# A change to a kernel

A Trainium2 kernel in Tile. Each change is traced through the code before it is run; then its result is given, and at the end why.

## The inputs

From the reference program:

~~~python
D_MODEL = 1024
BATCH = 1
SEQ = 512
DEPTH = 1
GRID_W = 64
CTX_LEN = 256
MLA_HEADS = 8
QK_NOPE = 64
QK_ROPE = 32
QK_HEAD = QK_NOPE + QK_ROPE
V_HEAD = 64
Q_LORA = 256
KV_LORA = 128
AXIS_DIM = QK_ROPE // 2
ROPE_BASE = 10000.0
Q_BLOCK = 128
MLA_WIDTH = MLA_HEADS * V_HEAD
GMLP_GROUPS = 8
GMLP_GROUP_DIM = 64
GMLP_WIDTH = GMLP_GROUPS * GMLP_GROUP_DIM
CHUNK = 128
D_MIX = MLA_WIDTH + GMLP_WIDTH
KV_COLS = KV_LORA + QK_ROPE
Q_START = KV_COLS
U_START = KV_COLS + Q_LORA
V_START = U_START + GMLP_WIDTH
IN_COLS = V_START + GMLP_WIDTH
D_FF = 2816
N_MOD = 9
EPS = 1e-6
kernel_name = "hymba_mla_gmlp_macaron_dit_layer"
_drawn_inputs = setup_inputs
def setup_inputs(seed: int = 0) -> dict:
    key = jax.random.key(seed)
    ks = jax.random.split(key, 26)
    f32 = jnp.float32
    def dense(k, shape, fan_in, gain=1.0):
        return jax.random.normal(k, shape, f32) * (gain * fan_in ** -0.5)
    def gain_vec(k, shape):
        return 1.0 + 0.02 * jax.random.normal(k, shape, f32)
    L = DEPTH
    return {
        "x": jax.random.normal(ks[0], (BATCH, SEQ, D_MODEL), f32),
        "c": jax.random.normal(ks[1], (BATCH, D_MODEL), f32),
        "ctx": jax.random.normal(ks[2], (BATCH, CTX_LEN, D_MODEL), f32),
        "c_ctx": jax.random.normal(ks[3], (D_MODEL,), f32),
        "w_ada": dense(ks[4], (L, D_MODEL, N_MOD * D_MODEL), D_MODEL, 0.5),
        "b_ada": 0.02 * jax.random.normal(ks[5], (L, N_MOD * D_MODEL), f32),
        "norm1_w": gain_vec(ks[6], (L, D_MODEL)),
        "ffn1_w1": dense(ks[7], (L, D_MODEL, D_FF), D_MODEL),
        "ffn1_w3": dense(ks[8], (L, D_MODEL, D_FF), D_MODEL),
        "ffn1_w2": dense(ks[9], (L, D_FF, D_MODEL), D_FF),
        "norm2_w": gain_vec(ks[10], (L, D_MODEL)),
        "w_in": dense(ks[11], (L, D_MODEL, IN_COLS), D_MODEL),
        "q_a_norm_w": gain_vec(ks[12], (L, Q_LORA)),
        "w_uq": dense(ks[13], (L, Q_LORA, MLA_HEADS * QK_HEAD), Q_LORA),
        "kv_a_norm_w": gain_vec(ks[14], (L, KV_LORA)),
        "w_ukv": dense(ks[15], (L, KV_LORA, MLA_HEADS * (QK_NOPE + V_HEAD)), KV_LORA),
        "q_norm_w": gain_vec(ks[16], (L, QK_HEAD)),
        "k_norm_w": gain_vec(ks[17], (L, QK_HEAD)),
        "v_norm_w": gain_vec(ks[18], (L, GMLP_GROUPS, GMLP_GROUP_DIM)),
        "w_s": dense(ks[19], (L, GMLP_GROUPS, CHUNK, CHUNK), CHUNK),
        "b_s": gain_vec(ks[20], (L, GMLP_GROUPS, CHUNK)),
        "w_out": dense(ks[21], (L, D_MIX, D_MODEL), D_MIX),
        "norm3_w": gain_vec(ks[22], (L, D_MODEL)),
        "ffn2_w1": dense(ks[23], (L, D_MODEL, D_FF), D_MODEL),
        "ffn2_w3": dense(ks[24], (L, D_MODEL, D_FF), D_MODEL),
        "ffn2_w2": dense(ks[25], (L, D_FF, D_MODEL), D_FF),
    }
def setup_inputs(seed=0):
    import zlib
    import numpy as np
    out = dict(_drawn_inputs(seed))
    spreads = {}
    factors = {'ctx': 8.0,
     'c_ctx': 2.791,
     'b_ada': 2.837,
     'norm1_w': 8.0,
     'norm2_w': 8.0,
     'q_a_norm_w': 30.691,
     'w_uq': 2.962,
     'kv_a_norm_w': 35.809,
     'q_norm_w': 26.722,
     'k_norm_w': 30.375,
     'v_norm_w': 34.678,
     'b_s': 34.398,
     'norm3_w': 37.916}
    for name, (base, spread) in spreads.items():
        noise = np.random.default_rng([zlib.crc32(name.encode()), seed]).standard_normal(out[name].shape)
        drawn = base * np.exp(spread * noise) if base else spread * noise
        out[name] = __import__('jax').numpy.asarray(drawn.astype(out[name].dtype))
    for name, factor in factors.items():
        out[name] = (out[name] * factor).astype(out[name].dtype)
    return out
~~~

## The kernel

This version passes the check below. Parts that the changes do not touch are left out, as marked.

~~~python
from contextlib import ExitStack
import concourse.bass as bass
import concourse.tile as tile
from concourse import mybir
from concourse.masks import make_identity
# ... lines 6 to 11 stand in the diff
PSUM = bass.MemoryType.PSUM
P = 128
D = 1024
NK = D // P
FF = 2816
NF = FF // P
HEADS = 8
NOPE = 64
ROPE = 32
# ... lines 21 to 28 stand in the diff
NCOLS = 105
def bc(ap, shape):
    return ap.to_broadcast(shape)
class Halves:
    def __init__(self, tiles):
        self.tiles = tiles
# ... lines 35 to 37 left out
class Stream:
    def __init__(self, nc, raw_pool, op_pool, op_bufs, dram):
        self.nc, self.raw_pool, self.op_pool, self.op_bufs, self.dram = nc, raw_pool, op_pool, op_bufs, dram
        self.cur = (-1, None)
    def raw(self, src, i):
        t = self.raw_pool.tile([P, 2048], F32, tag="raw", name=f"raw_{self.nc.next_id()}")
        self.nc.sync.dma_start(t, src[i])
        return t
    def split(self, dst, src, eng=None):
        self.nc.scalar.copy(dst[0], src)
        (eng or self.nc.vector).tensor_sub(dst[1], src, dst[0].bitcast(F32))
        return dst
    def operand(self, src, eng=None, shape=None):
        o = [self.op_pool.tile([P, 512], F32R, tag=f"op{p}", bufs=self.op_bufs, name=f"op{p}_{self.nc.next_id()}") for p in "hl"]
        self.split(o if shape is None else [t.rearrange(shape[0], **shape[1]) for t in o], src, eng)
        return o
    def halves(self, src, eng=None):
        o = [self.operand(src[:, i * 512 : i * 512 + 512], eng) for i in range(2)]
        return Halves([t[0] for t in o]), Halves([t[1] for t in o])
    def unit(self, u, pool=None, tag=None):
        if self.cur[0] != u // 2:
            self.cur = (u // 2, self.raw(self.dram, u // 2))
        src = self.cur[1][:, (u % 2) * 1024 : (u % 2) * 1024 + 1024]
        if pool is None:
            return self.halves(src)
        return self.split([pool.tile([P, 1024], F32R, bufs=1, name=f"{tag}{p}") for p in "hl"], src)
def mm3(nc, out, lhs, rhs, first, last, more=False):
    lh, ll = lhs
    rh, rl = rhs
    nc.tensor.matmul(out, lh, rh, start=first, stop=False, skip_group_check=more)
    nc.tensor.matmul(out, lh, rl, start=False, stop=False, skip_group_check=more)
    nc.tensor.matmul(out, ll, rh, start=False, stop=last, skip_group_check=more)
@with_exitstack
def layer_kernel(ctx: ExitStack, tc: tile.TileContext, xT, cvec, wfirst, wst, wada, wuq, wkpe, cols, wrope, bs, rope, out):
    nc = tc.nc
# ... lines 73 to 81 stand in the diff
    def mm():
        return ps.tile([P, 512], F32, tag="mm", bufs=4, name=f"mm_{nc.next_id()}")
    def bigs(n):
        return [t[:, i, :] for t in [big() for _ in range(n // 2)] for i in range(2)]
# ... lines 86 to 103 left out
    lat = lambda t, k: two(t[:, k, :])[:, :, 0:256]
    cxt = lambda t, k: two(t[:, k, :])[:, :, 256:384]
    parts = ((lat, 512, 0), (cxt, 256, 1))
    def seg_of(g):
        return ((g * 384, 256, 0), (g * 384 + 256, 128, 1))
    hctx = ExitStack()
    with right():
# ... lines 111 to 126 stand in the diff
        nc.sync.dma_start(x[:, k : k + 2, :], xT[:, k : k + 2, :])
    warm = mm()
    for i in range(6):
        nc.tensor.matmul(two(warm[:, :256]), ones, ones2, start=True, stop=True)
    for i in range(4):
        pt = mm()
        nc.tensor.matmul(pt, ones[0:1, :], crow[:, i * 512 : i * 512 + 512], start=True, stop=True)
        nc.scalar.activation(cb[:, i // 2, (i % 2) * 512 : (i % 2) * 512 + 512], pt, AF.Silu)
    nc.vector.tensor_scalar_add(b1, col[:, COL_B : COL_B + 72], 1.0)
    def ada_dot(raw, half, c, which, pool_side=False):
        if pool_side:
            pj = sp.tile([P, D], F32, tag="pjunk", bufs=2, name=f"pjunk_{nc.next_id()}")
# ... lines 139 to 145 stand in the diff
        )
    kinds = [("s", 0), ("a", 0), ("g", 0), ("s", 1), ("a", 1), ("g", 1), ("s", 2), ("a", 2), ("g", 2)]
    def mod_final(j, cs, which):
        kind, i = kinds[j]
        sl = slice(j * NK + cs.start, j * NK + cs.stop)
        a_ = acc[which][:, sl]
        if kind == "s":
            nc.vector.tensor_add(mod_s[i][which][:, cs], a_, col[:, sl])
        elif kind == "a":
            t = fp.tile([P, NK], F32, tag="mt", name=f"mt_{nc.next_id()}")
            nw = (COL_N1, COL_N2, COL_N3)[i]
            nc.vector.tensor_add(t[:, cs], a_, b1[:, sl])
            nc.vector.tensor_mul(mod_a[i][which][:, cs], t[:, cs], col[:, nw + cs.start : nw + cs.stop])
        else:
            nc.vector.tensor_add(mod_g[i][which][:, cs], a_, col[:, sl])
            if i != 1:
                nc.vector.tensor_scalar_mul(mod_g[i][which][:, cs], mod_g[i][which][:, cs], 0.5)
    def ada_raw(i):
        r = st.raw(wada, i)
# ... lines 165 to 169 left out
        for which in range(2 if items[0][0] < 5 else 1):
            for j, d, half in items:
                ada_dot(r, half, j * NK + d, which, i < 8 and which == 1)
            if i < 8:
                for j, d, half in items:
                    mod_final(j, slice(d, d + 1), which)
            elif (i - 8) % 4 == 3:
                mod_final(items[0][0], slice(0, NK), which)
    def rstd_of(pool, ssq, n, bufs=2):
        t = lambda s, b: pool.tile([P, n], F32, tag=f"{s}{n}", bufs=b, name=f"{s}_{nc.next_id()}")
        v, r0, r = t("rv", 1), t("ri", 1), t("rstd", bufs)
        nc.scalar.activation(r0, ssq, AF.Abs_reciprocal_sqrt, bias=epsc, scale=1.0 / D)
        nc.scalar.activation(v, ssq, AF.Identity, bias=epsc, scale=1.0 / D)
# ... lines 183 to 186 left out
    def make_h(pool, k, r, segs, i, oh, ol, o0):
        n = sum(s[1] for s in segs)
        x0 = segs[0][0]
        xr = pool.tile([P, n], F32, tag="xr", name=f"xr_{nc.next_id()}")
        hf = pool.tile([P, n], F32, tag="hf", name=f"hf_{nc.next_id()}")
        nc.gpsimd.tensor_mul(xr[:, :n], x[:, k, x0 : x0 + n], r[:, :n])
        for s0, sn, which in segs:
            nc.scalar.activation(
                hf[:, s0 - x0 : s0 - x0 + sn], xr[:, s0 - x0 : s0 - x0 + sn], AF.Identity,
                bias=mod_s[i][which][:, k : k + 1], scale=mod_a[i][which][:, k : k + 1],
            )
# ... lines 198 to 205 stand in the diff
        nc.scalar.copy(gh, v)
        nc.vector.tensor_sub(gl, v, gh.bitcast(F32))
    def evac_x(pt, dt, segs, i):
# ... lines 209 to 214 left out
    def evac_lat(pt, dt, i):
        nc.vector.scalar_tensor_tensor(lat(x, dt), two(pt), mod_g[i][0][:, dt : dt + 1], lat(x, dt), ALU.mult, ALU.add)
    class SsqAcc:
        def __init__(self, pool, n):
            self.pool, self.n = pool, n
            self.acc = None
        def add(self, dt, x0):
            n = self.n
            first = self.acc is None
            sq = self.pool.tile([P, n], F32, tag="sqa" if first else "sq", name=f"sq_{nc.next_id()}")
            nc.scalar.activation(sq[:, :n], x[:, dt, x0 : x0 + n], AF.Square)
            if first:
                self.acc = sq
            else:
                nc.gpsimd.tensor_add(self.acc[:, :n], self.acc[:, :n], sq[:, :n])
        def done(self):
            pt = mm()
            tc.keep_in_program_order(nc.tensor.matmul(pt[:, : self.n], ones, self.acc[:, : self.n], start=True, stop=True))
            return rstd_of(self.pool, pt[:, : self.n], self.n)
    sacc = sp.tile([P, 768], F32, bufs=1, name="sacc")
    for k in range(NK):
        sq = sacc if k == 0 else sp.tile([P, 768], F32, tag="sqx", bufs=3, name=f"sq0_{k}")
# ... lines 237 to 239 left out
    pts = [mm(), mm()]
# ... lines 241 to 243 left out
    rs = [rstd_of(sp, pts[0], 512, 1)]
    pts1 = sp.tile([P, 256], F32, bufs=1, name="ssqx")
    nc.scalar.copy(pts1, pts[1][:, :256])
    def first_h(k, which):
        sel, n, _ = parts[which]
        xa = sp.tile([P, 512], F32, tag="sg", name=f"xa0_{which}_{k}")
# ... lines 250 to 252 left out
        nc.scalar.activation(sel(hh, k), v, AF.Identity, bias=s_)
        nc.vector.scalar_tensor_tensor(sel(hl, k), v, s_, sel(hh, k).bitcast(F32), ALU.add, ALU.subtract)
    pbs = bigs(4) + [mm() for _ in range(4)]
    for k in range(NK):
        ada_raw(k)
        rw = raws.tile([P, 2048], F32, tag="raw", name=f"raw0_{k}")[:, :1024]
        nc.sync.dma_start(rw, wfirst[k])
        uh, ul = st.halves(rw, nc.gpsimd if k < 2 else None)
        first_h(k, 0)
        if k == 1:
            rs.append(rstd_of(sp, pts1, 256, 1))
            nc.scalar.activation(epsc2, epsc, AF.Silu)
        for i, pb in enumerate(pbs):
            c = slice(i * P, i * P + P)
            mm3(nc, two(pb), (uh[:, c], ul[:, c]), (lat(hh, k), lat(hl, k)), k == 0, k == NK - 1)
    for k in range(NK):
        first_h(k, 1)
    sctx.close()
# ... lines 271 to 277 stand in the diff
            return two(t)[:, :, 0:256]
        if g == "ctx":
            return two(t)[:, :, 256:384]
        return t[:, g : g + n]
    def up_units(f, u0):
        return [st.unit(u0 + 2 * f + w) for w in range(2)]
    def up1(f, us, pool, h, groups, only=None, part=None):
        gh, gl = gt[f] if f in gt else g_tile(f, pool)
        pbs, banks = part or ({}, bigs(2 * len(groups)))
        for w in range(2) if only is None else (only,):
            uh, ul = us[w] if isinstance(us, list) else st.unit(us + 2 * f + w)
            for g, n in groups:
                pb = banks.pop(0)
                pbs[g, w] = pb
                o = two(pb[:, :n]) if isinstance(g, str) else pb[:, :n]
                for k in range(NK):
                    s = slice(k * P, k * P + P)
# ... lines 295 to 336 stand in the diff
    kp_raw = rr[:, 512:768].rearrange("p (k e) -> p k e", k=NK)
    nc.sync.dma_start(ropet, rope)
    nc.sync.dma_start(kp_raw, wkpe)
    nc.sync.dma_start(rr[:, 384:448], wrope.partition_broadcast(P))
    nc.vector.tensor_copy(kpw[:, :, 0:ROPE], kp_raw)
    nc.vector.tensor_sub(kpw[:, :, ROPE:], kp_raw, kpw[:, :, 0:ROPE].bitcast(F32))
    nc.vector.tensor_add(i2, ident[0:64, 0:32], ident[0:64, 32:64])
# ... lines 344 to 347 left out
    for w in range(2):
        nc.vector.tensor_mul(cosw[:, w], ropet[:, :, 0:ROPE], bc(wr[:, w : w + 1, :], [P, 6, ROPE]))
        for h in range(2):
            for a in range(2):
                nc.vector.tensor_mul(
# ... lines 353 to 372 stand in the diff
        uh, ul = unit
        for k in range(NK):
            s = slice(k * P, k * P + P)
            mm3(nc, pt[:, :n], (uh[:, s], ul[:, s]), (hh[:, k, g : g + n], hl[:, k, g : g + n]),
                k == 0, k == NK - 1)
    def in_mm(g, part, t):
        g0 = g * 384
        if part == 0:
            t.append(mm())
            proj(t[0], uck, g0, 384)
        elif part == 1:
            t.append(bigs(2))
            for F in range(2):
                proj(t[1][F], uq[F], g0, 256)
        else:
            t.append(mm())
            for k in range(NK):
                nc.tensor.matmul(t[2][0:64, :384], kpw[:, k, :], hh[:, k, g0 : g0 + 384], start=k == 0, stop=False)
                nc.tensor.matmul(t[2][0:64, :384], kpw[:, k, :], hl[:, k, g0 : g0 + 384], start=False, stop=k == NK - 1)
    inA, inB = [], []
    in_mm(0, 0, inA)
    rB = sB.done()
# ... lines 395 to 401 stand in the diff
    qn = qpool.tile([P, 4, HEADS, QH], F32, name="qn")
    mixh = qpool.tile([P, 4, 512], F32R, name="mixh")
    mixl = qpool.tile([P, 4, 512], F32R, name="mixl")
    p2ctx = ExitStack()
    p2 = p2ctx.enter_context(tc.tile_pool(name="p2", bufs=1))
# ... lines 407 to 409 left out
    kpe = p2.tile([P, 6, ROPE], F32, name="kpe")
    kr = p2.tile([P, 6, ROPE], F32, name="kr")
# ... lines 412 to 416 left out
    p1ctx = ExitStack()
    with right():
        p1 = p1ctx.enter_context(tc.tile_pool(name="p1", bufs=2))
    p1actx = ExitStack()
    with right():
        p1a = p1actx.enter_context(tc.tile_pool(name="p1a", bufs=1))
# ... lines 423 to 427 left out
    def in_evac(g, pk, pq, pe):
        g0 = g * 384
        c = slice(g0, g0 + 384)
# ... lines 431 to 433 left out
        sqk = p1.tile([P, 384], F32, tag="t3", name=f"sqk{g}")
        nc.scalar.activation(sqk, pk[:, :384], AF.Square)
        c = slice(g * 256, g * 256 + 256)
        sq2 = p1.tile([P, 2, 256], F32, tag="t3", name=f"sqq{g}")
# ... lines 438 to 454 left out
    def projL(pt, unit):
        uh, ul = unit
# ... lines 457 to 460 left out
        pt = mm()
# ... lines 462 to 471 left out
    wq_raw = raws.tile([P, 2048], F32, tag="raw", name="wq_raw")[:, :1536]
# ... lines 473 to 492 left out
    def q_tile(t):
        pb = big()
# ... lines 495 to 518 left out
    kb = p1.tile([P, 6, ROPE], F32, tag="tb", bufs=1, name="kb")
    nc.gpsimd.tensor_tensor(rk, vk, nhalf[:, :6], ALU.pow)
    nc.vector.tensor_mul(sv, vk, rk)
    rope_apply(nc.gpsimd, kr, kpe, 1, slice(0, 6), ka, kb, None)
    nc.vector.tensor_mul(ka, kpe, kpe)
    nc.vector.tensor_reduce(sske, ka, axis=AX.X, op=ALU.add)
    nc.vector.tensor_scalar(sske, sske, QH * EPS, 1.0 / QH, ALU.add, ALU.mult)
    nc.vector.tensor_mul(sske, sske, vk)
    def v_norm(j, gv):
        pt = mm()
        for t in range(4):
            nc.tensor.transpose(pt[:, t * P : t * P + P], gv[:, t * P : t * P + P], ident)
        sq = p1.tile([P, 512], F32, tag="t3", name=f"sqg{j}")
        nc.scalar.activation(sq, pt, AF.Square)
        m8 = p1.tile([P, 8], F32, tag="m8", name=f"m8g{j}")
        nc.vector.tensor_reduce(m8, sq.rearrange("p (h d) -> p h d", d=64), axis=AX.X, op=ALU.add)
        nc.vector.tensor_scalar(m8, m8, 1.0 / 64, EPS, ALU.mult, ALU.add)
        nc.gpsimd.tensor_tensor(m8, m8, nhalf, ALU.pow)
        vn = p1.tile([P, 512], F32, tag="gv", name=f"vn{j}")
        nc.vector.tensor_mul(vn.rearrange("p (h d) -> p h d", d=64), pt.rearrange("p (h d) -> p h d", d=64),
                             bc(m8.unsqueeze(2), [P, 8, 64]))
        nc.scalar.copy(mixh[:, j, :], vn)
        nc.vector.tensor_sub(mixl[:, j, :], vn, mixh[:, j, :].bitcast(F32))
    p1actx.close()
    p3ctx = ExitStack()
    p3 = p3ctx.enter_context(tc.tile_pool(name="p3", bufs=2))
# ... lines 545 to 548 left out
    for j in range(4):
        pt = mm()
        projL(pt, st.unit(U_IN + 7 + j))
        gv = p1.tile([P, 512], F32, tag="gv", name=f"gv{j}")
        nc.scalar.activation(gv, pt, AF.Gelu_apprx_tanh)
        if prev:
            v_norm(*prev)
        prev = (j, gv)
    wkv = st.unit(U_KV, p3, "wkv")
# ... lines 558 to 563 stand in the diff
        kp = kctx.enter_context(tc.tile_pool(name="kpool", bufs=1))
    kn = kp.tile([P, 6, HEADS, QH], F32, name="kn")
    vv = kp.tile([P, 6, HEADS, P], F32R, name="vv")
    def k_tile(t):
        pb = big()
        s = slice(t * P, t * P + P)
        for n in range(2):
            m = slice(n * 512, n * 512 + 512)
            mm3(nc, pb[:, n, :], (ckvh[:, s], ckvl[:, s]), (wkv[0][:, m], wkv[1][:, m]), True, True)
        sq = p3.tile([P, 512], F32, tag="sqk", name=f"sqkt{t}")
        nc.scalar.activation(sq, pb[:, 0, :], AF.Square)
        m8 = p3.tile([P, HEADS], F32, tag="m8", name=f"m8k{t}")
        nc.vector.tensor_reduce(m8, sq.rearrange("p (h d) -> p h d", d=NOPE), axis=AX.X, op=ALU.add)
# ... lines 577 to 580 left out
        nc.vector.tensor_mul(kn[:, t, :, 0:NOPE], pb[:, 0, :].rearrange("p (h d) -> p h d", d=NOPE),
                             bc(m8.unsqueeze(2), [P, HEADS, NOPE]))
        nc.gpsimd.tensor_mul(kn[:, t, :, NOPE:], bc(kr[:, t : t + 1, :], [P, HEADS, ROPE]),
                             bc(n8.unsqueeze(2), [P, HEADS, ROPE]))
        r = rk[:, t : t + 1]
        v = pb[:, 1, :].rearrange("p (h d) -> p h d", d=64)
        nc.scalar.activation(vv[:, t, :, 0:64], v, AF.Copy, scale=r)
        nc.vector.scalar_tensor_tensor(vv[:, t, :, 64:P], v, r, vv[:, t, :, 0:64].bitcast(F32), ALU.mult, ALU.subtract)
    def gmlp_pair(j, p):
        pt = mm()
        s = slice(j * 256, j * 256 + 256)
        for t in range(2):
            m = slice((2 * p + t) * P, (2 * p + t) * P + P)
            mm3(nc, pt[:, t * 256 : t * 256 + 256], (mixh[:, j, m], mixl[:, j, m]), (wsu[0][:, s], wsu[1][:, s]), True, True)
        sg = p3.tile([P, 2, P], F32, tag="sg", name=f"sg{j}{p}")
        for h in range(2):
            r = slice(64 * h, 64 * h + 64)
            nc.vector.scalar_tensor_tensor(
                sg[r], pt.rearrange("p (b c) -> p b c", b=2)[r, :, h * P : h * P + P], col[r, COL_VW + j : COL_VW + j + 1],
                bc(bst[r, j : j + 1, :], [64, 2, P]), ALU.mult, ALU.add)
        c = slice(p * 256, p * 256 + 256)
        sf = sg.rearrange("p a b -> p (a b)")
# ... lines 603 to 614 left out
    def qk_head(h):
# ... lines 616 to 619 left out
        pt = mm()
# ... lines 621 to 625 left out
        for a in range(2):
            pb = mm()
# ... lines 628 to 633 left out
    def scores(h, t, tiles):
        qth, qtl, kth, ktl = tiles
        pb = big()
# ... lines 637 to 648 left out
    def probs_t(pe, pth, ptl, c0):
        c = slice(c0, c0 + P)
        for a in range(2):
# ... lines 652 to 654 left out
            src = pq[:, :384].rearrange("p (k c) -> p k c", c=P)
# ... lines 656 to 665 left out
        pt = mm()
# ... lines 667 to 678 left out
    def out_mm(pt, unit, dd, c, n):
        uh, ul = unit
# ... lines 681 to 692 left out
    for q in range(4):
        unit = st.unit(U_OG + q)
        for dd in range(2):
            pt = mm()
            out_mm(pt, unit, dd, slice(0, 512), 512)
            evac_lat(pt, q * 2 + dd, 1)
# ... lines 699 to 716 left out
    kctx.close()
    hactx = ExitStack()
    with right():
        hap = hactx.enter_context(tc.tile_pool(name="hap", bufs=1))
    def block(pool, name):
        return tuple(pool.tile([P, 4, 256], F32R, bufs=1, name=f"{name}{p}") for p in "hl")
    B11, B21 = block(hap, "b11"), block(hap, "b21")
    t3ctx = ExitStack()
# ... lines 725 to 733 stand in the diff
        nc.scalar.activation(hf[:, k, :], xr, AF.Identity, bias=mod_s[2][0][:, k : k + 1], scale=mod_a[2][0][:, k : k + 1])
        split([d[:, k % 4, :] for d in dst[k // 4]], hf[:, k, :])
    def out_group(g, sa, qs):
        for q in qs:
            unit = st.unit(U_OA + q)
            for dd in range(2):
                dt = q * 2 + dd
                pt = mm()
                out_mm(pt, unit, dd, slice(g * 256, g * 256 + 256), 256)
                evac_x(pt, dt, seg_of(g)[:1], 1)
                sa.add(dt, g * 384)
    sA, sB = SsqAcc(t3, 256), SsqAcc(t3, 256)
    out_group(0, sA, range(4))
    out_group(1, sB, range(2))
    rA = sA.done()
    for k in range(NK):
        h3_block(k, 0, rA, hfA, (B11, B21))
    out_group(1, sB, range(2, 4))
    ictx.close()
    qpool_ctx.close()
    hbctx = ExitStack()
    hbp = hbctx.enter_context(tc.tile_pool(name="hbp", bufs=1))
    B22 = block(hbp, "b22")
    T1, T2, T3, T4 = (block(hbp, f"t{i}") for i in range(1, 5))
    f2ctx = ExitStack()
    f2 = f2ctx.enter_context(tc.tile_pool(name="ffn2", bufs=2))
    gt.clear()
    def g2_tile(f):
        gt[f] = tuple(f2.tile([P, 512], F32R, tag=t, bufs=6, name=f"{t}_{nc.next_id()}") for t in ("gh", "gl"))
        return gt[f]
    t4ctx = ExitStack()
    t4 = t4ctx.enter_context(tc.tile_pool(name="t4", bufs=2))
    hfB = t4.tile([P, NK, 256], F32, bufs=1, name="hfB")
    B12 = block(t4, "b12")
    B = ((B11, B21), (B12, B22))
    def plain_mm(pb, unit, g):
        for k in range(NK):
            s = slice(k * P, k * P + P)
            blk = B[g][k // 4]
            mm3(nc, pb[:, :256], (unit[0][:, s], unit[1][:, s]), (blk[0][:, k % 4, :], blk[1][:, k % 4, :]), k == 0, k == NK - 1)
    def plain_evac(f, g, pb):
        gh, gl = gt[f]
        c = slice(g * 256, g * 256 + 256)
        evac_g(f2, pb, 256, gh[:, c], gl[:, c])
    g2_tile(0)
    us = up_units(0, U_UP2)
    pbA, pbB = bigs(2), bigs(2)
    plain_mm(pbA[0], us[0], 0)
    rB = sB.done()
    plain_mm(pbA[1], us[1], 0)
    plain_evac(0, 0, pbA)
    for k in range(NK):
        h3_block(k, 1, rB, hfB, (B12, B22))
# ... lines 787 to 794 stand in the diff
            unit = st.unit(U_UP2 + 2 * f + w)
            for g in range(2):
                plain_mm(pbs[g][w], unit, g)
        for g in range(2):
            plain_evac(f, g, pbs[g])
    for i in range(4):
# ... lines 801 to 803 left out
        nc.gpsimd.tensor_sub(hB2, hB2, hA1)
        nc.gpsimd.tensor_sub(hA2, hA2, hB2)
        for t, T in ((hA1, T1), (hB2, T2), (hB1, T3), (hA2, T4)):
# ... lines 807 to 871 stand in the diff
def kernel(**inputs):
    import numpy as np
    import concourse.bacc as bacc
# ... lines 875 to 877 left out
    W = {k: (v if k in ("x", "c", "ctx", "c_ctx") else v[0]) for k, v in a.items()}
    x, cx = W["x"][0], W["ctx"][0]
    seq = np.concatenate([x[:256], cx[:128], x[256:], cx[128:]], 0)
    xT = np.ascontiguousarray(seq.T.reshape(NK, P, 768).transpose(1, 0, 2))
    cvec = np.concatenate([W["c"][0], W["c_ctx"]])
    def tiles(w):
        k, m = w.shape
        return w.reshape(k // P, P, m // P, P).transpose(2, 1, 0, 3)
    def up_units(w1, w3):
        t = np.stack([tiles(w1), tiles(w3)], 1)
# ... lines 888 to 897 stand in the diff
        return np.concatenate(us, 0)
    wfirst = np.ascontiguousarray(us_first(up_units(W["ffn1_w1"][:, :512], W["ffn1_w3"][:, :512])))
    w_in = W["w_in"]
    wi = [w_in[:, 0:128], w_in[:, 160:288], w_in[:, 288:416]]
    wi += [w_in[:, 416 + 128 * j : 544 + 128 * j] for j in range(8)]
    wi = np.stack([w.reshape(NK, P, P).transpose(1, 0, 2).reshape(P, 1024) for w in wi])
    wkv = W["w_ukv"].reshape(P, HEADS, 2, 64).transpose(0, 2, 1, 3).reshape(1, P, 1024)
    ws = W["w_s"].transpose(2, 0, 1).reshape(1, P, 1024)
    def out_units(w):
# ... lines 907 to 915 stand in the diff
    first = t[:2].transpose(1, 2, 0, 3).reshape(NK, P, 2048)
    rest = t[2:].reshape(28, 2, P, D).transpose(0, 2, 1, 3).reshape(28, P, 2048)
    wada = np.ascontiguousarray(np.concatenate([first, rest], 0))
    wuq = np.ascontiguousarray(W["w_uq"].reshape(2, P, 768).transpose(1, 0, 2).reshape(P, 1536))
    wkpe = np.ascontiguousarray(w_in[:, 128:160].reshape(NK, P, ROPE).transpose(1, 0, 2))
    cl = lambda v: v.reshape(-1, P).T
    one64 = np.ones(64, f32)
    cols = np.concatenate([cl(W["b_ada"]), cl(W["norm1_w"]), cl(W["norm2_w"]), cl(W["norm3_w"]),
                           cl(W["q_a_norm_w"]), cl(W["kv_a_norm_w"]), cl(W["v_norm_w"]),
                           cl(np.concatenate([W["q_norm_w"][:64], one64])),
                           cl(np.concatenate([W["k_norm_w"][:64], one64]))], 1)
    cols = np.ascontiguousarray(cols)
    wrope = np.concatenate([W["q_norm_w"][64:], W["k_norm_w"][64:]])
    bs = np.ascontiguousarray(W["b_s"].reshape(4, 2, P).transpose(1, 0, 2).reshape(2, 512))
# ... lines 930 to 940 left out
    for name, arr in (("xT", xT), ("cvec", cvec), ("wfirst", wfirst), ("wst", wst), ("wada", wada), ("wuq", wuq), ("wkpe", wkpe),
# ... lines 942 to 949 left out
    return np.ascontiguousarray(o.transpose(2, 1, 0).reshape(512, D))[None]
~~~

## The check

Each version is built for the chip and then run in the instruction-level simulator with its race detector on. The run must end, and the outputs must be finite and agree with the reference within bounds. A version can fail by a data race, a semaphore race, a deadlock, NaN or inf, wrong values, a read of memory that it has not written, or a refusal by the build. The simulator fills memory that was never written with NaN and refuses most reads of bytes that still belong to an earlier tile. Tile gives a tile its slot at its first write; tiles of one tag take their slots in the order in which the code first writes them, while other ready work may be reordered; a deadlock over slots is found when the kernel is built.

## Change 1, to the kernel above

~~~diff
--- before.py
+++ after.py
@@ -6,6 +6,7 @@
 from concourse._compat import with_exitstack
 F32 = mybir.dt.float32
 F32R = mybir.dt.float32r
+BF16 = mybir.dt.bfloat16
 AF = mybir.ActivationFunctionType
 ALU = mybir.AluOpType
 AX = mybir.AxisListType
@@ -21,8 +22,13 @@
 QH = 96
 EPS = 1e-6
 SCALE = QH ** -0.5
-CHUNKS = [4, 4, 4, 4, 2, 4]
+CHUNKS1 = [4, 3, 3, 3, 3, 3, 3]
+CHUNKS2 = [4, 4, 4, 4, 2, 4]
 NFIRST = 4
+NPLAIN1 = 6
+NPLAIN2 = 2
+RAWS = 2
+OPS = 5
 GA, GB = (0, 384), (384, 384)
 COL_B, COL_N1, COL_N2, COL_N3 = 0, 72, 80, 88
 COL_QA, COL_KVA, COL_VW, COL_QN, COL_KN = 96, 98, 99, 103, 104
@@ -73,9 +79,9 @@
     left = lambda: tc.using_default_side("left")
     right = lambda: tc.using_default_side("right")
     const = ctx.enter_context(tc.tile_pool(name="const", bufs=1))
-    raws = ctx.enter_context(tc.tile_pool(name="raws", bufs=3))
+    raws = ctx.enter_context(tc.tile_pool(name="raws", bufs=RAWS))
     opp = ctx.enter_context(tc.tile_pool(name="ops", bufs=1))
-    st = Stream(nc, raws, opp, 6, wst)
+    st = Stream(nc, raws, opp, OPS, wst)
     ps = ctx.enter_context(tc.tile_pool(name="ps", bufs=1, space=PSUM))
     def big():
         return ps.tile([P, 2, 512], F32, tag="big", bufs=2, name=f"big_{nc.next_id()}")
@@ -111,16 +117,12 @@
         hpool = hctx.enter_context(tc.tile_pool(name="hpool", bufs=1))
     hh = hpool.tile([P, NK, 768], F32R, name="hh")
     hl = hpool.tile([P, NK, 768], F32R, name="hl")
-    kpw = hpool.tile([P, NK, 64], F32R, name="kpw")
-    cosw = hpool.tile([P, 2, 6, ROPE], F32, name="cosw")
-    sinw = hpool.tile([P, 2, 6, ROPE], F32, name="sinw")
-    i2 = hpool.tile([64, ROPE], F32, name="i2")
     fctx = ExitStack()
     fp = fctx.enter_context(tc.tile_pool(name="ffn1", bufs=2))
     cb = fp.tile([P, 2, D], F32, bufs=1, name="cb")
-    crow = fp.tile([1, 2 * D], F32, tag="junk", bufs=1, name="crow")
     sctx = ExitStack()
     sp = sctx.enter_context(tc.tile_pool(name="start", bufs=2))
+    crow = sp.tile([1, 2 * D], F32, tag="sqx", bufs=3, name="crow")
     nc.scalar.dma_start(crow, cvec)
     nc.scalar.dma_start(col, cols)
     for k in range(0, NK, 2):
@@ -139,7 +141,7 @@
             nc.gpsimd.tensor_mul(pj, raw[:, half * D : half * D + D], cb[:, which, :])
             nc.scalar.activation(pj, pj, AF.Copy, accum_out=acc[which][:, c : c + 1])
             return
-        junk = fp.tile([P, D], F32, tag="junk", bufs=1, name=f"junk_{nc.next_id()}")
+        junk = fp.tile([P, D], BF16, tag="junk", bufs=1, name=f"junk_{nc.next_id()}")
         nc.vector.scalar_tensor_tensor(
             junk, raw[:, half * D : half * D + D], 1.0, cb[:, which, :], ALU.mult, ALU.mult,
             accum_out=acc[which][:, c : c + 1],
@@ -198,8 +200,8 @@
         o = slice(o0, o0 + n)
         nc.vector.tensor_copy(oh[:, k, o], hf[:, :n])
         nc.vector.tensor_sub(ol[:, k, o], hf[:, :n], oh[:, k, o].bitcast(F32))
-    def evac_g(pool, pb, n, gh, gl):
-        sg = pool.tile([P, 512], F32, tag="sg", name=f"sg_{nc.next_id()}")
+    def evac_g(pool, pb, n, gh, gl, tag="sg", bufs=2):
+        sg = pool.tile([P, n], F32, tag=tag, bufs=bufs, name=f"sg_{nc.next_id()}")
         nc.scalar.activation(sg[:, :n], pb[0][:, :n], AF.Silu)
         nc.vector.tensor_mul(sg[:, :n], pb[1][:, :n], sg[:, :n])
         v = two(sg[:, :n]) if len(gh.shape) == 3 else sg[:, :n]
@@ -271,7 +273,7 @@
     gp = fctx.enter_context(tc.tile_pool(name="ffn1g", bufs=2))
     gt = {}
     def g_tile(f, pool):
-        gt[f] = tuple(pool.tile([P, 768], F32R, tag=t, bufs=6, name=f"{t}_{nc.next_id()}") for t in ("gh", "gl"))
+        gt[f] = tuple(pool.tile([P, 768], F32R, tag=t, bufs=5, name=f"{t}_{nc.next_id()}") for t in ("gh", "gl"))
         return gt[f]
     def span(t, g, n):
         if g == "lat":
@@ -295,42 +297,153 @@
                     mm3(nc, o, (uh[:, s], ul[:, s]), (span(h[0][:, k, :], g, n), span(h[1][:, k, :], g, n)),
                         k == 0, k == NK - 1)
                 if w == 1:
-                    evac_g(pool, (pbs[g, 0], pb), n, span(gh, g, n), span(gl, g, n))
+                    evac_g(pool, (pbs[g, 0], pb), n, span(gh, g, n), span(gl, g, n), *(("sg", 1), ("p1", 2))[g == 0])
         return pbs, banks
-    def down(f0, n, u0, groups, evac, qs=None):
-        per = 8 // n
-        for q in qs or range(8 // per):
-            uh, ul = st.unit(u0 + q)
-            for dd in range(per):
-                dt = q * per + dd
-                for g, gn in groups:
-                    pt = mm()
-                    for fi in range(n):
-                        s = slice((dd * n + fi) * P, (dd * n + fi) * P + P)
-                        gh, gl = gt[f0 + fi]
-                        mm3(nc, pt[:, :gn], (uh[:, s], ul[:, s]),
-                            (gh[:, g : g + gn], gl[:, g : g + gn]), fi == 0, fi == n - 1)
-                    evac(pt, dt, g, gn)
-    starts = [sum(CHUNKS[:i]) for i in range(len(CHUNKS))]
+    def down(f0, n, u0, groups, evac, dts=range(NK), cache=None):
+        us = {} if cache is None else cache
+        for dt in dts:
+            for g, gn in groups:
+                pt = mm()
+                for fi in range(n):
+                    q, o = divmod(dt * n + fi, 8)
+                    if q not in us:
+                        us[q] = st.unit(u0 + q)
+                    s = slice(o * P, o * P + P)
+                    gh, gl = gt[f0 + fi]
+                    mm3(nc, pt[:, :gn], (us[q][0][:, s], us[q][1][:, s]),
+                        (gh[:, g : g + gn], gl[:, g : g + gn]), fi == 0, fi == n - 1)
+                evac(pt, dt, g, gn)
+    starts1 = [sum(CHUNKS1[:i]) for i in range(len(CHUNKS1))]
+    starts2 = [sum(CHUNKS2[:i]) for i in range(len(CHUNKS2))]
     U_UP1, U_DN1, U_IN = 0, 44, 66
     U_KV, U_WS, U_OG, U_OA = U_IN + 11, U_IN + 12, U_IN + 13, U_IN + 17
     U_UP2 = U_IN + 22
     U_DN2 = U_UP2 + 44
     for f in range(NFIRST):
         gh, gl = g_tile(f, gp)
-        evac_g(gp, pbs[2 * f : 2 * f + 2], 512, span(gh, "lat", 512), span(gl, "lat", 512))
+        evac_g(gp, pbs[2 * f : 2 * f + 2], 512, span(gh, "lat", 512), span(gl, "lat", 512), ("sg", "c2")[f % 2], 1)
+    def split(dst, src):
+        nc.scalar.copy(dst[0], src)
+        nc.vector.tensor_sub(dst[1], src, dst[0].bitcast(F32))
+    def prod(pb, A, Bk, n, first=True):
+        for i in range(4):
+            s = slice(i * P, i * P + P)
+            mm3(nc, pb[:, :n], (A[0][:, s], A[1][:, s]), (Bk[0][:, i, :], Bk[1][:, i, :]), first and i == 0, i == 3, not first)
+    class Winograd:
+        def __init__(self, pool, n, u0, blocks, g_tile, sg_bufs):
+            self.sg_bufs = sg_bufs
+            self.pool, self.n, self.u0, self.blocks, self.g_tile = pool, n, u0, blocks, g_tile
+        def tmp(self, name, n, bufs=1):
+            return self.pool.tile([P, n], F32, tag=name, bufs=bufs, name=f"{name}_{nc.next_id()}")
+        def head(self, f):
+            n = self.n
+            r = st.raw(wst, (self.u0 + 2 * f) // 2)
+            q = [r[:, i * 512 : i * 512 + 512] for i in range(4)]
+            s1 = self.tmp("s1", 512)
+            nc.gpsimd.tensor_add(s1, q[2], q[3])
+            a11 = st.operand(q[0])
+            banks = [mm() for _ in range(4)] if f % 2 else bigs(4)
+            prod(banks[0], a11, self.blocks["B11"], n)
+            p1 = self.tmp("p1", n, 2)
+            nc.scalar.copy(p1, banks[0][:, :n])
+            return q, s1, banks, p1
+        def mid(self, hd):
+            n, bl = self.n, self.blocks
+            q, s1, (X, Y, Z, W), p1 = hd
+            prod(Z, st.operand(s1), bl["T1"], n)
+            prod(X, st.operand(q[1]), bl["B21"], n, False)
+            nc.gpsimd.tensor_sub(q[2], q[0], q[2])
+            nc.gpsimd.tensor_sub(q[0], s1, q[0])
+            nc.gpsimd.tensor_sub(q[1], q[1], q[0])
+            sl, c2 = self.tmp("sg", 2 * n, self.sg_bufs), self.tmp("c2", 2 * n, 1)
+            nc.scalar.activation(sl[:, 0:n], X[:, :n], AF.Silu)
+            prod(Y, st.operand(q[0]), bl["T2"], n)
+            u2, u3 = self.tmp("u2", n), self.tmp("u3", n)
+            nc.vector.tensor_add(u2, Y[:, :n], p1)
+            prod(W, st.operand(q[2]), bl["T3"], n)
+            nc.vector.tensor_add(u3, W[:, :n], u2)
+            nc.vector.tensor_add(c2[:, n:], Z[:, :n], u3)
+            return u2, sl, c2
+        def tail(self, f, hd, md):
+            n, bl = self.n, self.blocks
+            q, s1, (X, Y, Z, W), p1 = hd
+            u2, sl, c2 = md
+            prod(W, st.operand(q[3]), bl["T4"], n, False)
+            nc.vector.tensor_add(c2[:, 0:n], W[:, :n], u2)
+            prod(Z, st.operand(q[1]), bl["B22"], n, False)
+            nc.vector.tensor_add(sl[:, n:], Z[:, :n], u2)
+            nc.scalar.activation(sl[:, n:], sl[:, n:], AF.Silu)
+            nc.gpsimd.tensor_mul(c2, c2, sl)
+            split(self.g_tile(f), c2)
+        def run(self, f0, after):
+            hd = self.head(f0)
+            for f in range(f0, NF):
+                md = self.mid(hd)
+                nxt = self.head(f + 1) if f + 1 < NF else None
+                self.tail(f, hd, md)
+                hd = nxt
+                after(f)
     ada_next = 8
-    for f in range(NF):
-        up1(f, U_UP1, gp, (hh, hl), [("ctx", 256)] if f < NFIRST else [GA, GB])
+    def after1(f):
+        nonlocal ada_next
         if f >= NFIRST:
             for _ in range(2 if f < 6 or f % 2 else 1):
                 if ada_next < 36:
                     ada_raw(ada_next)
                     ada_next += 1
-        for ci, n in enumerate(CHUNKS[:-1]):
-            if f == starts[ci] + n + (1 if ci == 0 else 0):
-                down(starts[ci], n, U_DN1 + starts[ci], [GA, GB],
+        for ci, n in enumerate(CHUNKS1[:-1]):
+            if f == starts1[ci] + n + (1 if ci == 0 else 0):
+                down(starts1[ci], n, U_DN1 + starts1[ci], [GA, GB],
                      lambda pt, dt, g, gn: evac_x(pt, dt, seg_of(g // 384), 0))
+    t1ctx = ExitStack()
+    for f in range(NPLAIN1):
+        up1(f, U_UP1, gp, (hh, hl), [("ctx", 256)] if f < NFIRST else [GA, GB])
+        if f == NFIRST - 1:
+            with right():
+                t1 = t1ctx.enter_context(tc.tile_pool(name="t1", bufs=1))
+            hb = lambda k0, g0: tuple(t[:, k0 : k0 + 4, g0 : g0 + 384] for t in (hh, hl))
+            blocks = {"B11": hb(0, 0), "B21": hb(4, 0), "B22": hb(4, 384), "T1": hb(0, 384)}
+            for j in range(2, 5):
+                blocks[f"T{j}"] = tuple(t1.tile([P, 4, 384], F32R, name=f"u{j}{p}") for p in "hl")
+            B12 = blocks["T1"]
+            f32 = lambda b, p, i: b[p][:, i, :].bitcast(F32)
+            for i in range(4):
+                t = [gp.tile([P, 384], F32, tag=tag, bufs=b, name=f"tt{tag}{i}") for tag, b in (("p1", 2), ("p1", 2), ("u2", 1))]
+                if i == 0:
+                    c2 = gp.tile([P, 768], F32, tag="c2", bufs=1, name="ttc2")
+                    tmps = [c2[:, 0:384], c2[:, 384:768]]
+                    tmps += [gp.tile([P, n], F32, tag=tag, bufs=1, name=f"tt{tag}")[:, :384] for tag, n in (("s1", 512), ("u3", 384))]
+                B11, B21, B22 = (blocks[b] for b in ("B11", "B21", "B22"))
+                d = t[2]
+                def diff(dst, a, b):
+                    nc.gpsimd.tensor_sub(dst, f32(a, 0, i), f32(b, 0, i))
+                    nc.gpsimd.tensor_sub(d, f32(a, 1, i), f32(b, 1, i))
+                    nc.gpsimd.tensor_add(dst, dst, d)
+                def less(dst, a, b):
+                    nc.gpsimd.tensor_sub(dst, f32(a, 0, i), b)
+                    nc.gpsimd.tensor_add(dst, dst, f32(a, 1, i))
+                diff(t[0], B22, B12)
+                split([b[:, i, :] for b in blocks["T3"]], t[0])
+                diff(tmps[i], B12, B11)
+                less(t[1], B22, tmps[i])
+                split([b[:, i, :] for b in blocks["T2"]], t[1])
+                less(t[2], B21, t[1])
+                split([b[:, i, :] for b in blocks["T4"]], t[2])
+        after1(f)
+    for i in range(4):
+        split([b[:, i, :] for b in blocks["T1"]], tmps[i])
+    Winograd(gp, 384, U_UP1, blocks, lambda f: g_tile(f, gp), 1).run(NPLAIN1, after1)
+    t1ctx.close()
+    cctx = ExitStack()
+    with right():
+        cp = cctx.enter_context(tc.tile_pool(name="cpool", bufs=1))
+    kpw = cp.tile([P, NK, 64], F32R, name="kpw")
+    cosw = cp.tile([P, 2, 6, ROPE], F32, name="cosw")
+    sinw = cp.tile([P, 2, 6, ROPE], F32, name="sinw")
+    i2 = cp.tile([64, ROPE], F32, name="i2")
+    nctx = ExitStack()
+    with right():
+        npool = nctx.enter_context(tc.tile_pool(name="npool", bufs=2))
     rr = raws.tile([P, 2048], F32, tag="raw", name="ropraw")
     ropet = rr[:, 0:384].rearrange("p (t e) -> p t e", t=6)
     wr = rr[:, 384:448].rearrange("p (w e) -> p w e", w=2)
@@ -353,20 +466,21 @@
                     v5(sinw[:, w])[:, :, a, h, :], v5(ropet[:, :, ROPE:])[:, :, a, h, :],
                     bc(wv[:, w : w + 1, a, 1 - h, :], [P, 6, 8]),
                 )
-    def last_down(g, sa, qs):
+    caches = {}, {}
+    def last_down(g, sa, dts):
         def ev(pt, dt, g0, gn):
             evac_x(pt, dt, seg_of(g0 // 384), 0)
             sa.add(dt, g0)
-        down(starts[-1], CHUNKS[-1], U_DN1 + starts[-1], [(GA, GB)[g]], ev, qs)
-    sA, sB = SsqAcc(gp, 384), SsqAcc(gp, 384)
-    last_down(0, sA, range(4))
+        down(starts1[-1], CHUNKS1[-1], U_DN1 + starts1[-1], [(GA, GB)[g]], ev, dts, caches[g])
+    sA, sB = SsqAcc(npool, 384), SsqAcc(npool, 384)
+    last_down(0, sA, range(8))
     def normA():
         rA = sA.done()
         for k in range(NK):
-            make_h(gp, k, rA, seg_of(0), 1, hh, hl, 0)
-    last_down(1, sB, range(1))
+            make_h(npool, k, rA, seg_of(0), 1, hh, hl, 0)
+    last_down(1, sB, range(2))
     normA()
-    last_down(1, sB, range(1, 4))
+    last_down(1, sB, range(2, 8))
     uck = st.unit(U_IN)
     uq = [st.unit(U_IN + 1), st.unit(U_IN + 2)]
     def proj(pt, unit, g, n):
@@ -395,7 +509,8 @@
     in_mm(0, 1, inA)
     in_mm(0, 2, inA)
     for k in range(NK):
-        make_h(gp, k, rB, seg_of(1), 1, hh, hl, 384)
+        make_h(npool, k, rB, seg_of(1), 1, hh, hl, 384)
+    nctx.close()
     fctx.close()
     qpool_ctx = ExitStack()
     qpool = qpool_ctx.enter_context(tc.tile_pool(name="qpool", bufs=1))
@@ -558,6 +673,7 @@
     wsu = st.unit(U_WS, p3, "wsu")
     v_norm(*prev)
     p1ctx.close()
+    cctx.close()
     hctx.close()
     kctx = ExitStack()
     with right():
@@ -725,9 +841,6 @@
     with right():
         t3 = t3ctx.enter_context(tc.tile_pool(name="t3", bufs=2))
     hfA = t3.tile([P, NK, 256], F32, bufs=1, name="hfA")
-    def split(dst, src):
-        nc.scalar.copy(dst[0], src)
-        nc.vector.tensor_sub(dst[1], src, dst[0].bitcast(F32))
     def h3_block(k, g, r, hf, dst):
         xr = t3.tile([P, 256], F32, tag="xr", name=f"xr_{nc.next_id()}")
         nc.gpsimd.tensor_mul(xr, x[:, k, g * 384 : g * 384 + 256], r)
@@ -787,8 +900,7 @@
     for w in range(2):
         plain_mm(pbB[w], us[w], 1)
     plain_evac(0, 1, pbB)
-    NPLAIN = 2
-    for f in range(1, NPLAIN):
+    for f in range(1, NPLAIN2):
         g2_tile(f)
         pbs = bigs(2), bigs(2)
         for w in range(2):
@@ -807,65 +919,16 @@
             split([d[:, i, :] for d in T], t)
     t4ctx.close()
     t3ctx.close()
-    def prod(pb, A, Bk, first=True):
-        for i in range(4):
-            s = slice(i * P, i * P + P)
-            mm3(nc, pb[:, :256], (A[0][:, s], A[1][:, s]), (Bk[0][:, i, :], Bk[1][:, i, :]), first and i == 0, i == 3, not first)
-    def tmp(name, n=256, bufs=2):
-        return f2.tile([P, n], F32, tag=name, bufs=bufs, name=f"{name}_{nc.next_id()}")
-    def sw_head(f):
-        r = st.raw(wst, (U_UP2 + 2 * f) // 2)
-        q = [r[:, i * 512 : i * 512 + 512] for i in range(4)]
-        s1 = tmp("s1", 512)
-        nc.gpsimd.tensor_add(s1, q[2], q[3])
-        a11 = st.operand(q[0])
-        banks = [mm() for _ in range(4)] if f % 2 else bigs(4)
-        prod(banks[0], a11, B11)
-        p1 = tmp("p1")
-        nc.scalar.copy(p1, banks[0][:, :256])
-        return r, q, s1, banks, p1
-    def sw_mid(f, st_):
-        r, q, s1, (X, Y, Z, W), p1 = st_
-        prod(Z, st.operand(s1), T1)
-        prod(X, st.operand(q[1]), B21, False)
-        nc.gpsimd.tensor_sub(q[2], q[0], q[2])
-        nc.gpsimd.tensor_sub(q[0], s1, q[0])
-        nc.gpsimd.tensor_sub(q[1], q[1], q[0])
-        sl = tmp("sg", 512)
-        c2 = tmp("c2", 512)
-        nc.scalar.activation(sl[:, 0:256], X[:, :256], AF.Silu)
-        prod(Y, st.operand(q[0]), T2)
-        u2 = tmp("u2")
-        nc.vector.tensor_add(u2, Y[:, :256], p1)
-        prod(W, st.operand(q[2]), T3)
-        u3 = tmp("u3")
-        nc.vector.tensor_add(u3, W[:, :256], u2)
-        nc.vector.tensor_add(c2[:, 256:512], Z[:, :256], u3)
-        return u2, sl, c2
-    def sw_tail(f, st_, mid):
-        r, q, s1, (X, Y, Z, W), p1 = st_
-        u2, sl, c2 = mid
-        prod(W, st.operand(q[3]), T4, False)
-        nc.vector.tensor_add(c2[:, 0:256], W[:, :256], u2)
-        prod(Z, st.operand(q[1]), B22, False)
-        nc.vector.tensor_add(sl[:, 256:512], Z[:, :256], u2)
-        nc.scalar.activation(sl[:, 256:512], sl[:, 256:512], AF.Silu)
-        nc.gpsimd.tensor_mul(c2, c2, sl)
-        gh, gl = g2_tile(f)
-        split((gh, gl), c2)
     def ev3(pt, dt, g, gn):
         evac_lat(pt, dt, 2)
         nc.sync.dma_start(two(out[:, dt, :]), lat(x, dt))
-    head = sw_head(NPLAIN)
-    for f in range(NPLAIN, NF):
-        mid = sw_mid(f, head)
-        nxt = sw_head(f + 1) if f + 1 < NF else None
-        sw_tail(f, head, mid)
-        head = nxt
-        for ci, n in enumerate(CHUNKS[:-1]):
-            if f == starts[ci] + n:
-                down(starts[ci], n, U_DN2 + starts[ci], [(0, 512)], lambda pt, dt, g, gn: evac_lat(pt, dt, 2))
-    down(starts[-1], CHUNKS[-1], U_DN2 + starts[-1], [(0, 512)], ev3)
+    def after2(f):
+        for ci, n in enumerate(CHUNKS2[:-1]):
+            if f == starts2[ci] + n:
+                down(starts2[ci], n, U_DN2 + starts2[ci], [(0, 512)], lambda pt, dt, g, gn: evac_lat(pt, dt, 2))
+    blocks = {"B11": B11, "B21": B21, "B22": B22, "T1": T1, "T2": T2, "T3": T3, "T4": T4}
+    Winograd(f2, 256, U_UP2, blocks, g2_tile, 2).run(NPLAIN2, after2)
+    down(starts2[-1], CHUNKS2[-1], U_DN2 + starts2[-1], [(0, 512)], ev3)
     f2ctx.close()
     hbctx.close()
     hactx.close()
@@ -888,10 +951,10 @@
         return t.reshape(-1, P, 1024)
     def us_first(u):
         return u.reshape(8, P, NK, P).transpose(2, 1, 0, 3).reshape(NK, P, 1024)
-    def down_units(w2):
+    def down_units(w2, chunks):
         us, f0 = [], 0
         t = w2.reshape(NF, P, NK, P)
-        for n in CHUNKS:
+        for n in chunks:
             b = t[f0 : f0 + n].transpose(1, 2, 0, 3).reshape(P, n, 1024)
             us.append(b.transpose(1, 0, 2))
             f0 += n
@@ -907,9 +970,9 @@
         t = w.reshape(4, P, NK, P).transpose(1, 2, 0, 3).reshape(P, 4, 1024)
         return t.transpose(1, 0, 2)
     pad = np.zeros((1, P, 1024), f32)
-    us = [up_units(W["ffn1_w1"], W["ffn1_w3"]), down_units(W["ffn1_w2"]), wi, wkv, ws,
+    us = [up_units(W["ffn1_w1"], W["ffn1_w3"]), down_units(W["ffn1_w2"], CHUNKS1), wi, wkv, ws,
           out_units(W["w_out"][512:]), out_units(W["w_out"][:512]), pad,
-          up_units(W["ffn2_w1"], W["ffn2_w3"]), down_units(W["ffn2_w2"])]
+          up_units(W["ffn2_w1"], W["ffn2_w3"]), down_units(W["ffn2_w2"], CHUNKS2)]
     wst = np.concatenate(us, 0)
     wst = np.ascontiguousarray(wst.reshape(-1, 2, P, 1024).transpose(0, 2, 1, 3)).reshape(-1, P, 2048)
     t = W["w_ada"].reshape(D, 9, NK, P).transpose(1, 2, 3, 0)
~~~

### Trace

**Step 1. The hunks, in order.**
- Constants: BF16; `CHUNKS1` (seven chunks, sum 22) and `CHUNKS2`; `RAWS = 2` (was 3), `OPS = 5` (was 6).
- Setup: `raws` and `Stream` take the new depths. kpw, cosw, sinw and i2 leave hpool; crow moves to sp under tag "sqx".
- `ada_dot`: junk becomes bf16.
- `evac_g`: tag and bufs are parameters. `g_tile`: gh/gl bufs go from 6 to 5.
- `down`: walks `divmod(dt * n + fi, 8)` with a unit cache.
- `class Winograd`: used for FFN1 (n=384, f 6..21) and FFN2 (n=256). `after1`; T blocks built in plain trip 3; pools t1, cpool, npool.
- `last_down` takes dt ranges and caches. The closes of nctx and cctx are added.
- FFN2: old sw_* removed, `split` moved up, `after2`.
- Host: `down_units(w2, chunks)`.

**Step 2. crow and junk.** crow is [1, 2048] fp32 in a slot of tag "sqx", whose other tiles are [P, 768]; slots take the largest size. It is filled by `nc.scalar.dma_start(crow, cvec)` before the `ones[0:1, :]` matmuls read it. junk is written and not read in the printed lines; the sum goes to `accum_out=acc[which][:, c : c + 1]`. The printed reader of the result is acc, whose allocation is left out; narrowing junk alone does not alter that slice.

**Step 3. Does the Winograd algebra hold?** A raw tile holds w1 k0..3 (A11), w1 k4..7 (A12), and w3 likewise (A21, A22). s1 = A21+A22; q2 becomes A11−A21; q0 becomes s1−A11; q1 becomes A12−q0. X = A11·B11 + A12·B21 = C11. T1 = B12−B11, T2 = B22−T1, T3 = B22−B12, T4 = B21−T2. u2 = Y+p1, and W + u2 after `prod(W, st.operand(q[3]), bl["T4"], n, False)` gives C21. Z + u3 before the B22 product is C22; Z + u2 after it is C12. `split(self.g_tile(f), c2)` stores the two halves in group order. `st.operand(q[1])` comes before q1 is overwritten. The values are right.

**Step 4. T1 shares the B12 columns.** `"T1": hb(0, 384)` overwrites B12. The last plain user of B12 is up1 at f=5; the splits from `tmps[i]` stand after that loop, and Tile orders the overwrite behind those reads. The four tmps occupy the two halves of c2, s1 and u3. Each is read by its split before the Winograd tiles of those tags are written.

**Step 5. gh with five slots.** g_tile(5) is the sixth tile, while down(0..3) stands after up1(5). Can it block? Only the writes of gh/gl wait for tile 0. The matmuls of up1(5), `evac_g`'s Silu and its multiply do not need gh, so the op tiles of up1(5) are freed and down(0) proceeds. Later live counts are 4..7 at f=7 and 7..10 at f=10, below five.

**Step 6. PSUM in `after1`.** When f+1 is odd, head(f+1) asks for four mm tiles but writes only banks[0]. The other three take slots at their first write in mid(f+1), after down's tiles. Three slots therefore serve down, and no cycle comes from tag "mm".

**Step 7. raw with two slots.** In ordinary trips, head(f+1) loads raw f+1 while raw f is live. tail(f) then makes the last reads of raw f, and ada and down use the freed slot. Two slots suffice, provided nothing else keeps a raw tile.

What does `Stream.unit` keep? `if self.cur[0] != u // 2:` reloads only on a new pair; otherwise it reads the remembered tile. `st.raw`, called by head and by `ada_raw`, does not touch `cur`. Units per chunk equal n:
- ci=0: units 44..47, raws 22 and 23; ends on an even boundary.
- ci=1, at f=7: u0 = 44+4 = 48; q = 0..2 gives units 48, 49, 50, hence raws 24 and 25. It ends with cur = (25, tile), only the first half used.
- ci=2, at f=10: u0 = 44+7 = 51, and 51 // 2 = 25. The test finds cur[0] equal to 25 and reads the old tile's second half.

Between those calls the printed trips 8, 9 and 10 call only `st.raw` and `st.operand`, never `unit`. The omitted lines of `ada_raw` are not relied on beyond its visible `st.raw(wada, i)`. Raw tile 25 thus has an accessor at f=10. Its release depends on every accessor, so the slot stays held from f=7 to down at f=10.

**Step 8. Running trip f=8 with that slot held.** The order of first writes in tag raw is: raw 8 (head(8), before tail(7)), ada raws, down 24, down 25, raw 9 (head(9)). When raw 9 wants a slot, the two are raw 8 and down 25. Down 25 is pinned. Raw 8 is freed only after tail(8) reads it: `st.operand(q[3])` and `st.operand(q[1])`.

Can tail(8) be moved ahead of head(9)? The code order is `md = self.mid(hd)`, `nxt = self.head(f + 1)...`, `self.tail(f, hd, md)`. head(9) first-writes an op tile by `a11 = st.operand(q[0])`, which reads raw 9. tail(8)'s op tiles carry the same tags oph and opl, so they are first written after a11's. The cycle is: raw 9 waits for raw 8's release; that waits for tail(8)'s operands; those follow a11(9) in the op tags; a11(9) waits for raw 9's DMA. More op slots would not break this, because the block is order in the tag.

Could down at f=10 run early to free tile 25? It reads g tiles 7..9, made from later heads, and its op tiles also come after a11(9). No schedule escapes.

**Step 9. Does FFN2 share this?** `CHUNKS2` is all even and U_DN2 = 66+22+44 = 132 is even, so every chunk there ends on a pair boundary. The odd chunks of `CHUNKS1` are what carry a half-used raw tile across Winograd trips.

**Step 10. Remaining places.** npool, cpool and t1 open and close in stack order on the right side. The host passes `CHUNKS1` and `CHUNKS2` to the matching `down_units`. The SBUF total cannot be formed because allocations are left out.

**Step 11. Weighing.** Arithmetic, g slots and PSUM close. The slot cycle over raw and op at f=8 follows on every schedule. It should be met while the kernel is built, as a deadlock. The remaining doubts are a space refusal before it, or the builder treating the late reader differently.

Verdict before the run: it deadlocks (chance of passing: 7 in 100).

### Result

The version deadlocked.

~~~text
DeadlockException: Deadlock detected!
Tile raw_2673_2674 (needed by I-2675, InstDMACopy from kernel.py::50) is waiting for a slot of tag 'raw' of pool 'raws' (bufs=2); all of that tag's slots are held by raw_2229_2230, raw_2498_2499.
If the tiles on a line above must be live at the same time, raise bufs= for their tag or give some of them another tag.
  line 1009, in kernel: with tile.TileContext(nc, schedule_with_timeline_sim=True) as tc:
~~~

## Trying a fix

Steps 7 and 8 found this fault. Counting ids, `raw_2229_2230` is raw 8, `raw_2498_2499` is down's raw 25, kept by `st.cur` for f=10, and `raw_2673_2674` is head(9)'s load. `down` must forget its pair on return, which also covers raws 28 and 31.

~~~diff
--- before.py
+++ after.py
@@ -314,4 +314,5 @@
                         (gh[:, g : g + gn], gl[:, g : g + gn]), fi == 0, fi == n - 1)
                 evac(pt, dt, g, gn)
+        st.cur = (-1, None)
     starts1 = [sum(CHUNKS1[:i]) for i in range(len(CHUNKS1))]
     starts2 = [sum(CHUNKS2[:i]) for i in range(len(CHUNKS2))]
~~~

With the pair forgotten, raw 25 is released after unit 50 is split, so raw 9 gets its slot; f=10 reloads raw 25 with the same data. Raws 28 and 31 are handled alike, and no space is added. A second fault may be hidden: `uck` and `uq` want six op halves per tag against `OPS = 5`, and `wq_raw` shares two raw slots with left-out loads. The space total is unknown. Passing remains the likelier outcome. Chance of passing: 76 in 100.

The patched version passed the check.

The run confirms that `down`'s reset removes the deadlock and that the other changes pass with it; no chip ran it. The patch cures the fault and keeps both depth cuts. It gives up three shared loads: raws 25, 28 and 31 are loaded again by the next chunk. The count of ids rested on left-out lines of `ada_raw` and `evac_x`. The risks named for op halves and `wq_raw` did not come about.

## Why change 1 failed

The rule that decides is the message's slot rule together with first-write order within a tag: a tile whose first write still waits, for a slot or for the data it is written from, cannot be passed by a later tile of its tag, even if that later tile's first write would free the slot.

The kernel before the change had the same cache, but its even chunks from `U_DN1 = 44` always ended on a pair, and `raws` had three slots.

On a chip. The build stops while the instructions are being ordered, so no program exists and nothing reaches a chip.

The trace in hindsight. Steps 7 and 8 decided it, with the right cause.

Step 8 is false in "It reads g tiles 7..9, made from later heads" as a reason why tile 25 cannot be freed. The tile's reader is the `halves` split of unit 51, which touches no g tile; the op tag order alone bars it. Also, g tiles 7 and 8 come from earlier heads; only g tile 9 comes from `head(9)`.

Step 1 is false in "T blocks built in plain trip 3": T2, T3 and T4 are, but T1 is split after the loop.

Step 11's doubts are settled: the build reached ordering and reported the raw slots, and the patched version passed, so neither space nor a second fault stood behind it. Step 7 rested partly on the left-out lines of `ada_raw`.

To carry over. When a loader keeps a tile for a later call, count the tile's slot as held until that later read. Then check that the tag's other slots serve every tile first written in between, with each first write in the order of its tag. A change of chunk sizes or a cut in slots can each call for this check.
